# A change to a kernel

A Trainium2 kernel in raw Bass. Each change is traced through the code before it is run; then its result is given, and at the end why.

## The inputs

From the reference program:

~~~python
D_MODEL = 2048
BATCH = 1
SEQ = 128
DEPTH = 2
DEC_BATCH = 1
DEC_SEQ = 512
PAST_LEN = 128
GRID_W = 64
QBLOCK = 128
CHUNK = 128
ROPE_THETA = 10000.0
EPS = 1e-6
A_GROUPS = 8
A_GROUP_CH = 128
A_WIDTH = A_GROUPS * A_GROUP_CH
B_HEADS = 8
B_KV_HEADS = 2
B_HEAD_DIM = 128
B_GROUP = B_HEADS // B_KV_HEADS
B_WIDTH = B_HEADS * B_HEAD_DIM
B_KV_WIDTH = B_KV_HEADS * B_HEAD_DIM
IN0_WIDTH = 3 * A_WIDTH + 2 * B_WIDTH + 2 * B_KV_WIDTH
OUT0_WIDTH = A_WIDTH + B_WIDTH
C_HEADS = 16
C_QK_DIM = 64
C_V_DIM = 2 * C_QK_DIM
C_QK_WIDTH = C_HEADS * 2 * C_QK_DIM
C_V_WIDTH = C_HEADS * C_V_DIM
IN1_WIDTH = 2 * C_QK_WIDTH + 2 * C_V_WIDTH
LAMBDA_INIT_1 = 0.8 - 0.6 * math.exp(-0.3 * 1)
kernel_name = "hybrid_gmlp_gqa_diffattn_dit_step"
F32 = jnp.float32
_drawn_inputs = setup_inputs
def setup_inputs(seed: int = 0) -> dict:
    key = jax.random.key(seed)
    ks = jax.random.split(key, 32)
    D = D_MODEL
    def nrm(k, shape, s):
        return jax.random.normal(k, shape, F32) * s
    return {
        "x_prompt": nrm(ks[0], (BATCH, SEQ, D), 1.0),
        "x_sample": nrm(ks[1], (DEC_BATCH, DEC_SEQ, D), 1.0),
        "cache_k0": nrm(ks[2], (DEC_BATCH, PAST_LEN, B_KV_HEADS, B_HEAD_DIM), 1.0),
        "cache_v0": nrm(ks[3], (DEC_BATCH, PAST_LEN, B_KV_HEADS, B_HEAD_DIM), 1.0),
        "cache_k1": nrm(ks[4], (DEC_BATCH, PAST_LEN, C_HEADS, 2, C_QK_DIM), 1.0),
        "cache_v1": nrm(ks[5], (DEC_BATCH, PAST_LEN, C_HEADS, C_V_DIM), 1.0),
        "c": nrm(ks[6], (DEC_BATCH, D), 1.0),
        "c_ctx": nrm(ks[7], (D,), 1.0),
        "w_ada0": nrm(ks[8], (D, 3 * D), D ** -0.5),
        "b_ada0": nrm(ks[9], (3 * D,), 0.02),
        "norm_g0": 1.0 + nrm(ks[10], (D,), 0.02),
        "w_in0": nrm(ks[11], (D, IN0_WIDTH), D ** -0.5),
        "w_s0": nrm(ks[12], (A_GROUPS, CHUNK, CHUNK), CHUNK ** -0.5),
        "b_s0": nrm(ks[13], (A_GROUPS, CHUNK), 0.02),
        "q_norm_g0": 1.0 + nrm(ks[14], (B_HEAD_DIM,), 0.02),
        "k_norm_g0": 1.0 + nrm(ks[15], (B_HEAD_DIM,), 0.02),
        "w_out0": nrm(ks[16], (OUT0_WIDTH, D), OUT0_WIDTH ** -0.5),
        "w_ada1": nrm(ks[17], (D, 3 * D), D ** -0.5),
        "b_ada1": nrm(ks[18], (3 * D,), 0.02),
        "norm_g1": 1.0 + nrm(ks[19], (D,), 0.02),
        "w_in1": nrm(ks[20], (D, IN1_WIDTH), D ** -0.5),
        "lambda_q1": nrm(ks[21], (C_QK_DIM,), 0.1),
        "lambda_k1": nrm(ks[22], (C_QK_DIM,), 0.1),
        "lambda_q2": nrm(ks[23], (C_QK_DIM,), 0.1),
        "lambda_k2": nrm(ks[24], (C_QK_DIM,), 0.1),
        "subln_g1": 1.0 + nrm(ks[25], (C_V_DIM,), 0.02),
        "w_out1": nrm(ks[26], (C_V_WIDTH, D), C_V_WIDTH ** -0.5),
        "final_g": 1.0 + nrm(ks[27], (D,), 0.02),
    }
def setup_inputs(seed=0):
    import zlib
    import numpy as np
    out = dict(_drawn_inputs(seed))
    spreads = {}
    factors = {'cache_k0': 6.216,
     'cache_v0': 5.251,
     'norm_g0': 3.244,
     'b_s0': 6.481,
     'q_norm_g0': 8.0,
     'k_norm_g0': 2.832,
     'norm_g1': 3.269,
     'lambda_q1': 8.0,
     'lambda_k1': 8.0,
     'lambda_q2': 2.668,
     'subln_g1': 30.908,
     'final_g': 7.99,
     'cache_k1': 8.0,
     'cache_v1': 8.0}
    for name, (base, spread) in spreads.items():
        noise = np.random.default_rng([zlib.crc32(name.encode()), seed]).standard_normal(out[name].shape)
        drawn = base * np.exp(spread * noise) if base else spread * noise
        out[name] = jnp.asarray(drawn.astype(out[name].dtype))
    for name, factor in factors.items():
        out[name] = (out[name] * factor).astype(out[name].dtype)
    return out
~~~

## The kernel

This version passes the check below. Parts that the changes do not touch are left out, as marked.

~~~python
import math
from contextlib import ExitStack
import concourse.bass as bass
from concourse import mybir
F32 = mybir.dt.float32
F32R = mybir.dt.float32r
I32 = mybir.dt.int32
ACT = mybir.ActivationFunctionType
ALU = mybir.AluOpType
AX_X = mybir.AxisListType.X
P = 128
D = 2048
KT = D // P
NC = 512
TS, TT = 4, 5
NTOK = TT * P
EPS = 1e-6
UNITS = KT // 2
RAW = 4
ADA = 4
RING = 4
AHEAD = 2
FEED = 2
# ... lines 24 to 44 stand in the diff
ADA_AT = {u: n for n, (kind, u) in enumerate(FIRST_A) if kind == "ada"}
W_AT = [FIRST_A.index(("w", j)) for j in range(8)]
# ... lines 47 to 75 left out
def kernel_program(nc, a, outs):
# ... lines 77 to 79 left out
    with ctx:
        def sb(name, shape, dt=F32):
            return ctx.enter_context(nc.sbuf_tensor(name, shape, dt))
        def sem(name):
            return ctx.enter_context(nc.semaphore(name))
# ... lines 85 to 88 left out
        ada_raw = raw[:, RAW * 2 * NC:(RAW * 2 + ADA) * NC].rearrange("p (i n) -> p i n", n=NC)
        w_hi = sb("w_hi", [P, RING, NC], F32R)
        w_lo = sb("w_lo", [P, RING, NC], F32R)
        stage = sb("stage", [P, TT, NC])
        tables = sb("tables", [P, 2 * TS * P])
        rope_c = tables[:, 0:TS * P]
        rope_s = tables[:, TS * P:2 * TS * P]
# ... lines 96 to 105 stand in the diff
        gq = sb("gq", [P, P])
        gk = sb("gk", [P, P])
        gsub = sb("gsub", [P, P])
        bsT = sb("bsT", [P, 8])
        small = sb("small", [P, 96])
        work = sb("work", [P, 3 * D])
# ... lines 112 to 126 left out
        rope_a = sb("rope_a", [P, TS * P])
        qT = [sb("qT_hi", [P, NTOK], F32R), sb("qT_lo", [P, NTOK], F32R)]
        q_low = [sb("q_low_hi", [P, NTOK], F32R), sb("q_low_lo", [P, NTOK], F32R)]
        kT = [sb("kT_hi", [P, NTOK + P], F32R), sb("kT_lo", [P, NTOK + P], F32R)]
# ... lines 131 to 137 stand in the diff
                  blk[1], stage]
        x_old = blk[0]
        gate_b = work[:, 2 * TT * NC:(2 * TT + 2) * NC].rearrange("p (k n) -> p k n", k=2)
        gate_bias = rope_a[:, :]
        ws_t = sb("ws_t", [P, 1024])
        third = sb("third", [P, 640])
# ... lines 144 to 150 stand in the diff
        junk = wT[0][:, 0:2, :].rearrange("p k q -> p (k q)")
        ssq = sb("ssq", [P, 20])
        rstd = sb("rstd", [P, TT])
# ... lines 154 to 156 left out
        ps = ctx.enter_context(nc.psum_tensor("ps", [P, 8, NC], F32))
        TURN = 5
        SC = 6
        MOD = 6
        MOD_ROWS = (7, 5)
# ... lines 162 to 167 stand in the diff
        o_d = [dram("o0", (TT, P, D)), dram("o1", (TT, P, D))]
        kn_d = dram("kn", (L0.heads, P, P))
        x_d = dram("x1", (TT, P, D))
        x2_d = dram("x2", (TT, P, D))
        w_landed = [sem(f"w_landed{i}") for i in range(RAW)]
        raw_taken = sem("raw_taken")
# ... lines 174 to 178 left out
        w_hi_ready = sem("w_hi_ready")
        w_lo_ready = sem("w_lo_ready")
        w_used = sem("w_used")
        acc_ready = sem("acc_ready")
# ... lines 183 to 190 left out
        setup_in = sem("setup_in")
        setup_act = sem("setup_act")
        setup_dve = sem("setup_dve")
        ada0_taken = sem("ada0_taken")
        ada0_read = sem("ada0_read")
# ... lines 196 to 201 stand in the diff
        o_in = [sem(f"o_in{n}") for n in range(2)]
        g_in = sem("g_in")
        tanh_done = sem("tanh_done")
        src_ready = sem("src_ready")
        turn_ready = sem("turn_ready")
        turn_mid = sem("turn_mid")
# ... lines 208 to 249 left out
                self.o_stored = s("o_stored")
                self.o_free = s("o_free")
# ... lines 252 to 257 stand in the diff
            if u in ADA_B:
                b = ADA_B.index(u)
                eng.wait_ge(spare_landed[b % 2], 16 * (b // 2 + 1))
            else:
                eng.wait_ge(w_landed[ADA_AT[u] % RAW], 16 * (ADA_AT[u] // RAW + 1))
# ... lines 263 to 268 left out
        def _(sp):
            def load_ada(part, tiles):
                m, name, col = part
                w = a[name].rearrange("(t p) n -> t p n", p=P)
                for kt in tiles:
                    if kt >= ADA or not isinstance(m, int) or m > 0:
# ... lines 275 to 284 stand in the diff
                        load_ada(tail, (12 + 2 * i, 13 + 2 * i))
# ... lines 286 to 316 stand in the diff
                    name, col = "w_ada0", (m // 2 + m % 2 * 4) * NC
                else:
                    name, i, col = "w_in0", u, 4096
                sp.dma_start(dst, unit(name, i)[:, :, col:col + NC]).then_inc(landed, 16)
                for x in setup_at.get(n, ()):
                    sp.dma_start(*setup[x]).then_inc(setup_in, 16)
            def shift_scale(m):
# ... lines 324 to 334 stand in the diff
            with sp.Fori(0, 6) as i:
                load_chunk(i + C_P0, "w_in0", i * NC, ada=shift_scale(i + 2), tail=shift_scale(i + 1))
# ... lines 337 to 356 left out
            for t in range(TT):
                y = y_sample[0][t * P:(t + 1) * P, :] if t < TS else y_prompt[0]
                sp.wait_ge(fin_ready, t + 1)
                sp.dma_start(y[:, 3 * NC:4 * NC], last_x[3][:, t, :]).then_inc(fin_stored, 16)
                sp.wait_ge(fin_scaled, t + 1)
                sp.dma_start(y[:, 2 * NC:3 * NC], last_x[2][:, t, :]).then_inc(fin_stored, 16)
                sp.dma_start(y[:, 0:2 * NC].rearrange("p (j n) -> p j n", j=2), halves[:, :, t, :]).then_inc(
# ... lines 364 to 375 left out
        pace1g = Pace([x * 6 // 5 for x in AT1], SLOTS)
# ... lines 377 to 384 stand in the diff
                return W_AT[kt // 2] % RAW
            return kt // 2 % RAW
        def wait_slot_used(eng, c, kt):
            k = kt - RING
            if k >= 0:
                eng.wait_ge(w_used, c * 15 + (k + 1 + W_CREDIT))
            elif k == -1:
                eng.wait_ge(acc_ready, c * 5 + ACC_CREDIT)
            else:
                eng.wait_ge(w_used, (c - 1) * 15 + (KT + k + 1 + W_CREDIT))
        def attention_pe(pe, L, h, order=None, tiles=()):
# ... lines 396 to 402 left out
            def turn(q, blocks):
# ... lines 404 to 495 left out
        def _(pe):
            def feed_turn(F, kt):
                if kt % 4 == 0:
                    pe.wait_ge(src_ready, 4 * F + kt // 4 + 1)
                if kt > 0 and F % 2 == 0:
                    pe.wait_ge(turn_mid, 8 * F + kt)
                elif kt > 0:
                    pe.wait_ge(turn_free, 16 * F + kt)
                for t in range(TT):
                    last = nc.tensor.transpose(ps[:, TURN + t // TS, t % TS * P:(t % TS + 1) * P],
                                               block_tile(F, kt // 4, t)[:, kt % 4 * P:(kt % 4 + 1) * P], ident)
                last.then_inc(turn_ready, 1)
            def project_tile(c, n, kt, step=None, F=None):
# ... lines 509 to 539 left out
            def project_chunk(c, n, step=None, F=None, by_tiles=False):
# ... lines 541 to 546 left out
                for kt in range(BY_TILES if by_tiles else KT):
                    if F is not None and kt + FEED < KT:
                        feed_turn(F, kt + FEED)
                        if kt == 0:
                            run_idle(3)
# ... lines 552 to 577 stand in the diff
                    pe.wait_ge(ada0_read, m // 2)
                for x in range(4):
                    at = m % 2 * 8 + 2 * x
                    last = nc.tensor.matmul(ps[:, MOD_ROWS[0], at:at + 2], rows[m % 2][:, x * P:(x + 1) * P],
                                            sel_col, start=True, stop=True)
                last.then_inc(ada0_done, 1)
# ... lines 584 to 607 left out
            def finish(steps):
                for _ in steps:
# ... lines 610 to 637 stand in the diff
                steps = attention_pe(pe, L0, i, order, tiles)
# ... lines 639 to 680 left out
        def square_out(act, h):
            act.wait_ge(S[1].t_free, h * L1.n_bank + 1)
            for t in range(TT):
                last = nc.scalar.activation(squares[1][:, t, :], o_head[:, t, :], ACT.Square,
                                            accum_out=small[:, 40 + t:41 + t])
            last.then_inc(S[1].squared, 1)
        def attention_act(act, L, h, order=None, last_head=False):
            s = S[L.n]
            NT, NS = L.n_turn, L.n_scores
            def turn(r, pieces):
                act.wait_ge(s.t_ready, h * NT + (r + 1))
                for (c0, c1), dst, *rows in pieces:
                    r0, r1, to, scale = rows or (0, P, 0, 1.0)
                    dst, src = dst[to:to + r1 - r0, :], ps[r0:r1, turn_bank(r), c0:c1]
# ... lines 695 to 766 left out
        def _(act):
            def split_hi(c, kt):
                i = kt // 2
                if isinstance(c, int) and c == C_L0:
                    act.wait_ge(w_landed[W_AT[i] % RAW], 16 * (W_AT[i] // RAW + 1))
                else:
                    act.wait_ge(w_landed[i % RAW],
                                (c - C_L0) * 16 * (UNITS // RAW) + 16 * (i // RAW + 1 + len(ADA_AT) // RAW))
                wait_slot_used(act, c, kt)
                nc.scalar.copy(w_hi[:, kt % RING, :], w_raw[:, w_at(c, kt), kt % 2, :]).then_inc(w_hi_ready, 1)
# ... lines 777 to 785 left out
            def evacuate(c, n, step=None):
                act.wait_ge(stage_free, n + 1)
                for t in range(TT):
                    act.wait_ge(acc_ready, c * 5 + (t + 1 + ACC_CREDIT))
                    nc.scalar.copy(stage[:, t, :], ps[:, t, :]).then_inc(acc_free, 1)
# ... lines 791 to 793 left out
            def evacuate_gate(c, n):
                act.wait_ge(stage_free, n + 1)
                for t in range(TT):
                    act.wait_ge(acc_ready, c * 5 + (t + 1 + ACC_CREDIT))
                    nc.scalar.activation(stage[:, t, :], ps[:, t, :], ACT.Tanh, scale=0.5).then_inc(tanh_done, 1)
            def feed_hi(F, kt):
                if F % 2 == 0:
# ... lines 801 to 807 stand in the diff
                return lambda kt: feed_hi(F, kt + FEED) if kt + FEED < KT else None
            def square_tile(n, m):
                act.drain()
                act.wait_ge(out_done, n * TT + m + 1)
                nc.scalar.activation(junk, stage[:, m, :], ACT.Square,
                                     accum_out=ssq[:, bass.ds((n % 4) * TT + m, 1)]).then_inc(sq_done, 1)
            def stepper(steps, pace, n=0):
                def beside(kt):
# ... lines 816 to 818 left out
            def finish(steps):
                for _ in steps:
                    pass
            act.wait_ge(columns_in, 16)
# ... lines 823 to 857 stand in the diff
            with act.Fori(0, 2) as i:
                split_chunk(i + (C_L0 + 1))
                evacuate(i + (C_L0 + 1), i + 1)
# ... lines 861 to 907 left out
            with act.Fori(0, 3) as g:
                steps = chain(attention_act(act, L1, g * 4 + x) for x in range(4))
                for n in range(3):
# ... lines 911 to 913 left out
                    rows = stepper(steps, pace1, n)
# ... lines 915 to 935 left out
        def rsqrt(dve, x, r, t):
            for _ in rsqrt_parts(dve, x, r, t):
                pass
            dve.drain()
# ... lines 940 to 1131 left out
        def _(dve):
            def split_lo(c, kt):
                dve.wait_ge(w_hi_ready, c * KT + (kt + 1))
                nc.vector.tensor_tensor(w_lo[:, kt % RING, :], w_raw[:, w_at(c, kt), kt % 2, :],
                                        w_hi[:, kt % RING, :].bitcast(F32), ALU.subtract).then_inc(w_lo_ready, 1)
# ... lines 1137 to 1164 left out
            def ada_columns(n, l, i, bank=MOD_ROWS[0]):
                dve.wait_ge(mod_ready, n + 1)
                nc.vector.tensor_tensor(modcol[l][:, bass.ds(i * 4, 4), :],
                                        ps[:, bank, 0:8].rearrange("p (k c) -> p k c", c=2),
# ... lines 1169 to 1178 stand in the diff
                    at = 4 * b + 16 * m
                    last = nc.vector.tensor_tensor(modcol[0][:, at:at + 4, :],
                                                   ps[:, MOD_ROWS[0], m * 8:m * 8 + 8].rearrange("p (k c) -> p k c", c=2),
                                                   vcol[:, 64 + at:68 + at].unsqueeze(2).to_broadcast([P, 4, 2]), ALU.add)
                last.then_inc(ada0_read, 1)
                dve.drain()
                scale = modcol[0][:, 16 + 4 * b:20 + 4 * b, :]
                nc.vector.scalar_tensor_tensor(scale, scale, 1.0,
                                               vcol[:, 32 + 4 * b:36 + 4 * b].unsqueeze(2).to_broadcast([P, 4, 2]),
                                               ALU.add, ALU.mult)
# ... lines 1189 to 1202 left out
            def row_norms(t0=0, t1=TT):
                dve.drain()
                nc.vector.tensor_reduce(small[:, 60 + t0:60 + t1],
                                        ssq[:, :].rearrange("p (j t) -> p t j", j=4)[:, t0:t1, :], AX_X, ALU.add)
                dve.drain()
                nc.vector.tensor_scalar(small[:, 65 + t0:65 + t1], small[:, 60 + t0:60 + t1], 1.0 / D, EPS,
                                        ALU.mult, ALU.add)
                dve.drain()
                rsqrt(dve, small[:, 65 + t0:65 + t1], rstd[:, t0:t1], small[:, 70 + t0:70 + t1])
# ... lines 1212 to 1221 stand in the diff
                else:
                    dve.wait_ge(o_in[b % 2], F // 2 * 32 + (b // 2 + 1) * 16)
                    dve.wait_ge(g_in, F // 2 * 64 + (b + 1) * 16)
                    nc.vector.scalar_tensor_tensor(x, stage[:, :, :] if b > 0 else blk[1], 0.5, x, ALU.mult, ALU.mult)
                dve.drain().then_inc(src_ready, 1)
            def feed_lo(F, kt):
                src = h5 if F % 2 == 0 else turned
                dve.wait_ge(turn_hi, 16 * F + kt + 1)
                nc.vector.tensor_tensor(hT_lo[:, kt, :], src, hT_hi[:, kt, :].bitcast(F32),
# ... lines 1231 to 1239 stand in the diff
            def feed_step(F, k):
                if k == 0:
# ... lines 1242 to 1252 left out
            def stepper(steps, pace, n=0, first=None, ada=None, tiles=EVEN_TILES, second=None):
                def beside(kt):
# ... lines 1255 to 1265 left out
            def finish(steps):
                for _ in steps:
                    pass
            dve.sem_inc(acc_free, 5)
            dve.sem_inc(mod_free, 1)
# ... lines 1271 to 1298 stand in the diff
                    nc.vector.tensor_tensor(lam4[:, 2 * k, :], lam4[:, 2 * k, :], lam4[:, 2 * k + 1, :], ALU.mult)
                dve.drain()
                nc.vector.tensor_reduce(small[:, 8:10], lam4[:, :, :].rearrange("p (a b) d -> p a b d", b=2)[:, :, 0, :],
                                        AX_X, ALU.add)
                nc.vector.tensor_scalar(gsub[:, :], gsub[:, :], 1.0 - LAMBDA_INIT, None, ALU.mult)
                nc.vector.tensor_scalar(gq[:, :], gq[:, :], L0.scale, None, ALU.mult)
                dve.drain().then_inc(setup_dve, 1)
            def lambda_full():
                dve.wait_ge(setup_act, 2)
# ... lines 1308 to 1343 stand in the diff
            first_norm = norm_head(dve, 0)
# ... lines 1345 to 1472 left out
        def _(pool):
            def wait(s, value):
                pool.wait_ge(s, value)
                pool.sem_inc(pool_passed, 1)
# ... lines 1477 to 1542 left out
            def free_stage(n):
                wait(stage_stored, n * 16 + 16)
                pool.sem_inc(stage_free, 1)
# ... lines 1546 to 1553 left out
            def store_spatial(t, buf):
                wait(sp_free, t * 2 + 2)
                o = o_d[0][t] if isinstance(t, int) else o_d[0][bass.ds(t, 1)].squeeze(0)
                pool.dma_start(o[:, 0:1024], buf[:, 1024:2048]).then_inc(sp_stored, 16)
            pool.sem_inc(stage_free, 1)
            for s in S:
# ... lines 1560 to 1571 stand in the diff
                pool.dma_start(slot(F, b)[:, TS, :], prompt[:, cols]).then_inc(x_in[b % 2], 16)
# ... lines 1573 to 1578 left out
            wait(tables_in, 16 * 3)
# ... lines 1580 to 1613 left out
            def load_old(src, j):
                col = bass.ds(j * NC, NC)
                pool.dma_start(x_old[:, 0:TS, :], src[0][:, :, col]).then_inc(xo_in, 16)
                pool.dma_start(x_old[:, TS, :], src[1][:, col]).then_inc(xo_in, 16)
            load_spatial(3, sp_bufs[0], sp_in)
            load_bias(0, 0)
            wait(S[0].v_split, 8)
            load_spatial(4, sp_bufs[1], sp_last_in)
            store_spatial(3, sp_bufs[0])
            wait(sp_stored, 64)
            pool.sem_inc(stage_free, 1)
            store_spatial(4, sp_bufs[1])
            wait(sp_stored, 80)
            load_y(0, 0)
            wait(S[0].t_ready, 80)
            load_g(0, 0)
            store_stage(10, z_at(0, 10))
            def feed_y(l, F):
# ... lines 1632 to 1638 stand in the diff
                    load_g(l, b)
# ... lines 1640 to 1646 stand in the diff
                    pool.dma_start(t[:, :], a["rope"][1, n]).then_inc(copied, 16)
                for g in range(2):
                    pool.dma_start(new_k0[0][:, g, :], kn_d[4 * g]).then_inc(copied, 16)
                pool.dma_start(new_v0[0].rearrange("t h d -> t (h d)"), z_d[0][0, :, TS, 256:512]).then_inc(copied, 16)
            def results1():
                for g in range(4):
                    heads = slice(4 * g, 4 * g + 4)
                    pool.dma_start(new_k1[0][:, heads].rearrange("t h m d -> t (h m d)"),
                                   z_d[1][3 * g + 1, :, TS, :]).then_inc(copied, 16)
                    pool.dma_start(new_v1[0][:, heads].rearrange("t h d -> t (h d)"),
                                   z_d[1][3 * g + 2, :, TS, :]).then_inc(copied, 16)
                pool.drain()
                for j in range(4):
                    pool.dma_start(last_g[j], a["final_g"][j * NC:(j + 1) * NC].unsqueeze(0).to_broadcast([P, NC])).then_inc(
                        fg_in, 16)
            def output(l, F, n0, s0, src, dst):
# ... lines 1663 to 1671 left out
                dst = dst.rearrange("t p d -> p t d")
# ... lines 1673 to 1685 left out
                else:
                    pool.dma_start(last_x[2], x2_d.rearrange("t p d -> p t d")[:, :, 2 * NC:3 * NC]).then_inc(
                        fin_in[2], 16)
                    wait(ada_taken, 16 * KT)
                    for k in range(2):
                        wait(w_lo_ready, C_END * KT - 2 + 2 * k)
# ... lines 1692 to 1694 left out
                wait(xo_free, n0 + 4)
                store_stage(s0 + 3, dst[:, :, 3 * NC:4 * NC])
            x1 = (x_d.rearrange("t p d -> p t d")[:, 0:TS, :], x_d[TS])
            output(0, 1, 0, 11, x0, x_d)
# ... lines 1699 to 1705 stand in the diff
                store_stage(15 + n, z_at(1, n))
# ... lines 1707 to 1712 left out
            def head1(h, first=False, v=True):
# ... lines 1714 to 1719 left out
                wait(S[1].pv_ready, h * 3 + 1)
# ... lines 1721 to 1735 left out
            wait(gb_free, 4)
            load_bias(1, 0)
            wait(S[1].v_split, 16)
# ... lines 1739 to 1741 left out
            wait(S[1].t_ready, 160)
# ... lines 1743 to 1745 left out
            wait(fin_stored, 16 * 3 * TT)
            wait(copied, 16 * 13)
def shape_constants():
    import numpy as np
# ... lines 1750 to 1757 stand in the diff
    for l, dk in enumerate((128, 64)):
        half = dk // 4
        freqs = np.float32(10000.0) ** (-np.arange(half, dtype=np.float32) / np.float32(half))
        cols = []
# ... lines 1762 to 1770 left out
def column_inputs(inputs):
    import numpy as np
# ... lines 1773 to 1779 stand in the diff
        "w_ada0", "b_ada0", "w_in0", "q_norm_g0", "k_norm_g0", "w_out0",
# ... lines 1781 to 1799 left out
~~~

## The check

Each version is built for the chip and then run in the instruction-level simulator with its race detector on. The run must end, and the outputs must be finite and agree with the reference within bounds. A version can fail by a data race, a semaphore race, a deadlock, NaN or inf, wrong values, a read of memory that it has not written, or a refusal by the build. The simulator fills memory that was never written with NaN and refuses most reads of bytes that still belong to an earlier tile.

## Change 1, to the kernel above

~~~diff
--- before.py
+++ after.py
@@ -24,21 +24,19 @@
 BY_TILES = 12
 W_CREDIT = RING
 ACC_CREDIT = 1
-N_SETUP = 1 + 3 + 4 + 1
+N_SETUP = 3 + 4 + 1
 LAMBDA_INIT = 0.8 - 0.6 * math.exp(-0.3)
 N_ADA0 = 64
-X_AFTER = (2, 10, 16, 22)
-FEED_AT = (34, 44, 54)
-SPLIT = [u for u in range(N_ADA0) if u % 2 == 0]
-PLAIN = [u for u in range(N_ADA0) if u not in SPLIT]
-PLAIN_CHUNK = len(PLAIN) // 8
-C_L0 = 2 * len(SPLIT) // KT
+N_PAIRS = N_ADA0 // 2
+COLUMNS_AFTER = {4 * m + 5: m for m in range(7)}
+PROJECT_AFTER = {8 * b + 11 + x: 4 * b + x for b in range(3) for x in range(4)}
+C_L0 = 0
 C_P0 = C_L0 + 3
 C_O0 = C_P0 + 8
 C_L1 = C_O0 + 4
 C_O1 = C_L1 + 16
 C_END = C_O1 + 4
-W_UNIT_AFTER = {63: (0, 1), 64: (2, 3, 4, 5, 6, 7)}
+W_UNIT_AFTER = {16 * b + 7 + 4 * x: (2 * b + x,) for b in range(4) for x in range(2)}
 FIRST = [x for u in range(N_ADA0) for x in [("ada", u)] + [("w", j) for j in W_UNIT_AFTER.get(u + 1, ())]]
 ADA_B = [u for u in range(60) if u % 6 in (1, 3)]
 FIRST_A = [x for x in FIRST if x[0] == "w" or x[1] not in ADA_B]
@@ -96,10 +94,10 @@
         consts = sb("consts", [P, 258])
         ident = consts[:, 0:128]
         ones = consts[:, 128:256]
-        sel_col = consts[0:4, 256:258]
+        sel_col = consts[:, 256:258]
         vcol = sb("vcol", [P, P])
         ada_sum = sb("ada_sum", [P, 2, NC])
-        rows = [ada_sum[0:4, n, :] for n in range(2)]
+        rows = [ada_sum[:, n, :] for n in range(2)]
         cond = sb("cond", [P, 4 * KT])
         cond4 = cond[:, :].rearrange("p (k c) -> p k c", c=4)
         modcol = [sb(f"modcol{l}", [P, 32, 2]) for l in range(2)]
@@ -131,7 +129,6 @@
         vv = [sb("v_hi", [P, TT + 1, P], F32R), sb("v_lo", [P, TT + 1, P], F32R)]
         wT = [sb("wT_hi", [P, 5, 256], F32R), sb("wT_lo", [P, 5, 256], F32R)]
         oT = sb("oT", [P, 256])
-        cst = wT[1][:, 0, :]
         blk = [work[:, n * TT * NC:(n + 1) * TT * NC].rearrange("p (t n) -> p t n", t=TT) for n in range(2)]
         last_x = [raw[:, 0:TT * NC].rearrange("p (t n) -> p t n", t=TT),
                   raw[:, TT * NC:2 * TT * NC].rearrange("p (t n) -> p t n", t=TT),
@@ -144,7 +141,7 @@
         first_map = [weights[:, u, :] for u in range(TS)] + [wts_p]
         second_map = [third] * TS + [ws_t[:, 640:768]]
         last_g = [rope_c[:, :], rope_s[:, :], ws_t[:, 0:NC], ws_t[:, NC:2 * NC]]
-        last_block = [ada_raw[:, t, :] for t in range(TS)] + [rope_a[:, :]]
+        last_x0 = ada_raw.rearrange("p i n -> p (i n)")
         sp_bufs = [stage[:, 0:4, :].rearrange("p t n -> p (t n)"), work[:, 0:D]]
         h5 = work[:, 5120:5120 + NTOK]
         lam4 = work[:, 5760:6016].rearrange("p (n d) -> p n d", n=4)
@@ -162,6 +159,9 @@
         def turn_bank(r):
             return {1: SC, 2: SC + 1}.get(r, TURN)
         turned = ps[:, TURN:TURN + 2, :].rearrange("p a b -> p (a b)")[:, 0:NTOK]
+        ADA0_ROW = 5
+        x_square = [ps[:, 2 * n:2 * n + 2, :].rearrange("p a b -> p (a b)")[:, 0:NTOK] for n in range(2)]
+        root_wide = x_square[0]
         def dram(name, shape):
             return nc.dram_tensor(name, shape, F32, kind="Internal").ap()
         z_d = [dram("z0", (11, P, TT, NC)), dram("z1", (16, P, TT, NC))]
@@ -196,6 +196,12 @@
         ada0_done = sem("ada0_done")
         row_taken = sem("row_taken")
         x0_in = [sem(f"x0_in{b}") for b in range(4)]
+        consts_in = sem("consts_in")
+        square_taken = sem("square_taken")
+        squares_summed = sem("squares_summed")
+        sums_ready = sem("sums_ready")
+        roots_ready = sem("roots_ready")
+        roots_wide = sem("roots_wide")
         sq_done = sem("sq_done")
         out_done = sem("out_done")
         x_in = [sem(f"x_in{n}") for n in range(2)]
@@ -252,6 +258,15 @@
         S = [AttnSems(0), AttnSems(1)]
         block = ctx.enter_context(nc.Block())
         spare = [at[:, :].rearrange("p (k n) -> p k n", n=NC) for at in (ws_t, tables)]
+        x0_blocks = [work[:, 0:4 * NTOK], work[:, 4 * NTOK:8 * NTOK], stage[:, :, :].rearrange("p t n -> p (t n)")]
+        def x0_at(kt):
+            if kt < 12:
+                at = x0_blocks[kt // 4][:, kt % 4 * NTOK:(kt % 4 + 1) * NTOK]
+            elif kt < 15:
+                at = last_x0[:, (kt - 12) * NTOK:(kt - 11) * NTOK]
+            else:
+                return rope_a[:, :], last_x0[:, 3 * NTOK:3 * NTOK + P]
+            return at[:, 0:TS * P], at[:, TS * P:NTOK]
         def ada0_buffer(u):
             return spare[ADA_B.index(u) % 2] if u in ADA_B else w_raw[:, ADA_AT[u] % RAW, :, :]
         def wait_ada0_landed(eng, u):
@@ -275,10 +290,20 @@
                         sp.wait_ge(ada_taken, m * KT + (kt + 1 - ADA))
                         sp.sem_inc(raw_taken, 1)
                     sp.dma_start(ada_raw[:, kt % ADA, :], w[kt][:, bass.ds(col, NC)]).then_inc(ada_landed[kt % ADA], 16)
+            def wait_raw_taken(at):
+                held, v = FIRST_A[at]
+                if held == "w":
+                    sp.wait_ge(w_lo_ready, C_L0 * KT + 2 * v + 2)
+                else:
+                    sp.wait_ge(ada0_taken, v + 1)
+                sp.sem_inc(raw_taken, 1)
             def load_chunk(c, name, col, ada=None, tail=None):
                 for i in range(UNITS):
-                    sp.wait_ge(w_lo_ready, c * KT + (2 * i + 2 - 2 * RAW))
-                    sp.sem_inc(raw_taken, 1)
+                    if isinstance(c, int) and c == C_L0 + 1 and i < RAW:
+                        wait_raw_taken(len(FIRST_A) - RAW + i)
+                    else:
+                        sp.wait_ge(w_lo_ready, c * KT + (2 * i + 2 - 2 * RAW))
+                        sp.sem_inc(raw_taken, 1)
                     sp.dma_start(w_raw[:, i % RAW, :, :], unit(name, i)[:, :, bass.ds(col, NC)]).then_inc(
                         w_landed[i % RAW], 16)
                     if i < 2 and tail is not None:
@@ -286,31 +311,30 @@
                     if i >= 2 and ada is not None:
                         load_ada(ada, (2 * i - 4, 2 * i - 3))
             sp.dma_start(vcol[:, :], a["columns"]).then_inc(columns_in, 16)
-            setup = [(consts[:, :], a["layout"]), (gq[:, :], a["q_norm_g0"].unsqueeze(0).to_broadcast([P, P])),
+            sp.dma_start(consts[:, :], a["layout"]).then_inc(consts_in, 16)
+            for b in range(3):
+                sp.dma_start(x0_blocks[b], a["tokens"][:, b * 4 * NTOK:(b + 1) * 4 * NTOK]).then_inc(x0_in[b], 16)
+            for dst, c0, c1 in ((last_x0[:, 0:3 * NTOK], 12 * NTOK, 15 * NTOK), (rope_a[:, :], 15 * NTOK, 15 * NTOK + TS * P),
+                                (last_x0[:, 3 * NTOK:3 * NTOK + P], 15 * NTOK + TS * P, 16 * NTOK)):
+                sp.dma_start(dst, a["tokens"][:, c0:c1]).then_inc(x0_in[3], 16)
+            setup = [(gq[:, :], a["q_norm_g0"].unsqueeze(0).to_broadcast([P, P])),
                      (gk[:, :], a["k_norm_g0"].unsqueeze(0).to_broadcast([P, P])),
                      (gsub[:, :], a["subln_g1"].unsqueeze(0).to_broadcast([P, P])),
                      (bsT[:, :], a["spatial_bias"])]
             for n, name in enumerate(("lambda_q1", "lambda_k1", "lambda_q2", "lambda_k2")):
                 setup.append((lam4[:, n, :], a[name].unsqueeze(0).to_broadcast([P, 64])))
-            setup_at = {n: (n - 2,) for n in range(2, 11)}
+            setup_at = {n: (n - 2,) for n in range(2, 10)}
             for n, (kind, u) in enumerate(FIRST):
                 if kind == "ada" and u in ADA_B:
                     b = ADA_B.index(u)
                     if b >= 2:
-                        sp.wait_ge(ada0_taken, PLAIN.index(ADA_B[b - 2]) + 1)
+                        sp.wait_ge(ada0_taken, ADA_B[b - 2] + 1)
                         sp.sem_inc(raw_taken, 1)
                     dst, landed = spare[b % 2], spare_landed[b % 2]
                 else:
                     at = FIRST_A.index((kind, u))
                     if at >= RAW:
-                        held, v = FIRST_A[at - RAW]
-                        if held == "w":
-                            sp.wait_ge(w_lo_ready, C_L0 * KT + 2 * v + 2)
-                        elif v in SPLIT:
-                            sp.wait_ge(w_lo_ready, 2 * SPLIT.index(v) + 2)
-                        else:
-                            sp.wait_ge(ada0_taken, PLAIN.index(v) + 1)
-                        sp.sem_inc(raw_taken, 1)
+                        wait_raw_taken(at - RAW)
                     dst, landed = w_raw[:, at % RAW, :, :], w_landed[at % RAW]
                 if kind == "ada":
                     m, i = u // UNITS, u % UNITS
@@ -324,11 +348,11 @@
                 return m + A1, "w_ada1", m * NC
             def gate(l, j):
                 return j + (G0, G1)[l], f"w_ada{l}", j * NC + 2 * D
-            sp.wait_ge(ada0_taken, len(PLAIN))
+            sp.wait_ge(ada0_taken, N_ADA0)
             sp.sem_inc(raw_taken, 1)
             for dst, src in ((rope_c, a["rope"][0, 0]), (rope_s, a["rope"][0, 1]), (ws_t[:, :], a["spatial_weights"])):
                 sp.dma_start(dst, src).then_inc(tables_in, 16)
-            sp.wait_ge(turn_ready, KT)
+            sp.wait_ge(turn_mid, KT)
             sp.sem_inc(raw_taken, 1)
             load_chunk(C_L0 + 1, "w_in0", 3072, ada=shift_scale(0))
             load_chunk(C_L0 + 2, "w_in0", 3584, ada=shift_scale(1), tail=shift_scale(0))
@@ -377,8 +401,6 @@
         def slot(F, b):
             return blk[(b + (F == 2)) % 2]
         def block_tile(F, b, t):
-            if F == 0 and b >= 2:
-                return stage[:, t, :] if b == 2 else last_block[t]
             return slot(F, b)[:, t, :]
         def w_at(c, kt):
             if isinstance(c, int) and c == C_L0:
@@ -552,26 +574,29 @@
                     project_tile(c, n, kt, step, F)
                 if by_tiles:
                     project_tiles(c, n, step)
-            def ada0_unit(u):
-                m = u // UNITS
-                if u % UNITS == 0 and m >= 2:
+            def square_sums():
+                pe.wait_ge(squares_summed, 1)
+                for t in range(TT):
+                    last = nc.tensor.matmul(ps[:, MOD_ROWS[0], 16 + t:17 + t], third[:, t * P:(t + 1) * P], ones[:, 0:1],
+                                            start=True, stop=True)
+                last.then_inc(sums_ready, 1)
+            def spread_roots():
+                pe.wait_ge(roots_ready, 1)
+                for c0, c1 in ((0, TS * P), (TS * P, NTOK)):
+                    last = nc.tensor.matmul(root_wide[:, c0:c1], ones, third[:, c0:c1], start=True, stop=True)
+                last.then_inc(roots_wide, 1)
+            def ada0_pair(i):
+                m = i // 4
+                if i % 4 == 0 and m >= 2:
                     pe.wait_ge(row_taken, m - 1)
-                if u in PLAIN:
+                for u in (2 * i, 2 * i + 1):
                     wait_ada0_landed(pe, u)
-                for k in range(2):
-                    kt = u % UNITS * 2 + k
-                    if u in SPLIT:
-                        tile = 2 * SPLIT.index(u) + k
-                        pe.wait_ge(w_lo_ready, tile + 1)
-                        for w in (w_hi, w_lo):
-                            last = nc.tensor.matmul(ps[:, m % 2, :], cst[:, kt * 4:kt * 4 + P], w[:, tile % RING, :],
-                                                    start=(kt == 0 and w is w_hi), stop=False)
-                        last.then_inc(*((acc_ready, 5) if tile % KT == KT - 1 else (w_used, 1)))
-                    else:
-                        last = nc.tensor.matmul(ps[:, m % 2, :], oT[:, kt * 4:kt * 4 + P], ada0_buffer(u)[:, k, :],
-                                                start=False, stop=(kt == KT - 1))
-                if u in PLAIN:
-                    last.then_inc(ada0_taken, 1)
+                for j in range(4):
+                    kt = i % 4 * 4 + j
+                    last = nc.tensor.matmul(ps[32 * j:32 * j + 32, ADA0_ROW + m % 2, :], oT[:, 2 * kt:2 * kt + 32],
+                                            ada0_buffer(2 * i + j // 2)[:, j % 2, :], start=(i % 4 == 0), stop=(i % 4 == 3))
+                    if j % 2 == 1:
+                        last.then_inc(ada0_taken, 1)
             def ada0_finish(m):
                 pe.wait_ge(row_taken, m + 1)
                 if m >= 2:
@@ -610,28 +635,20 @@
                     pass
             pe.sem_inc(w_used, W_CREDIT)
             pe.sem_inc(acc_ready, ACC_CREDIT)
-            beside = {}
-            for m in range(7):
-                beside[8 * m + 10 if m else 16] = [("finish", m)]
-            for b in range(3):
-                for x in range(4):
-                    beside.setdefault(FEED_AT[b] + 2 * x, []).append(("turn", 4 * b + x))
-            beside.setdefault(63, []).append(("turn", 12))
+            pe.wait_ge(consts_in, 16)
             pe.wait_ge(setup_dve, 1)
-            for u in range(N_ADA0):
-                ada0_unit(u)
-                for kind, x in beside.get(u + 1, ()):
-                    if (kind, x) == ("finish", 0):
-                        pe.wait_ge(setup_in, 16 * N_SETUP)
-                    if kind == "finish":
-                        ada0_finish(x)
-                    else:
-                        feed_turn(0, x)
+            square_sums()
+            for i in range(N_PAIRS):
+                ada0_pair(i)
+                if i == 1:
+                    spread_roots()
+                if i + 1 in COLUMNS_AFTER:
+                    ada0_finish(COLUMNS_AFTER[i + 1])
+                if i + 1 in PROJECT_AFTER:
+                    project_tile(C_L0, 0, PROJECT_AFTER[i + 1], F=0)
             ada0_finish(7)
-            for kt in range(KT):
+            for kt in range(12, KT):
                 project_tile(C_L0, 0, kt, F=0)
-                if kt < 3:
-                    feed_turn(0, 13 + kt)
             project_chunk(C_L0 + 1, 1)
             project_chunk(C_L0 + 2, 2, finish_at(2, 0, False))
             def pair0(i, pace, order=None, tiles=(), ada=True):
@@ -801,7 +818,7 @@
                     act.wait_ge(turn_mid, 8 * F + kt + 1)
                     src = h5
                 else:
-                    act.wait_ge(turn_ready, 16 * F + kt + 1)
+                    act.wait_ge(turn_ready, 16 * F + (kt - 15))
                     src = turned
                 nc.scalar.copy(hT_hi[:, kt, :], src).then_inc(turn_hi, 1)
             def feed_beside(F):
@@ -823,35 +840,24 @@
             nc.scalar.activation(small[:, 64:96], vcol[:, 0:32], ACT.Tanh, scale=0.5).then_inc(setup_act, 1)
             act.sem_inc(S[0].s_exp, 1)
             act.sem_inc(S[1].s_exp, 1)
-            def split_ada(u):
-                wait_ada0_landed(act, u)
-                for k in range(2):
-                    tile = 2 * SPLIT.index(u) + k
-                    wait_slot_used(act, tile // KT, tile % KT)
-                    nc.scalar.copy(w_hi[:, tile % RING, :], ada0_buffer(u)[:, k, :]).then_inc(w_hi_ready, 1)
-            def square_block(b):
-                act.wait_ge(x0_in[b], 32)
-                for t in range(TT):
-                    act.drain()
-                    nc.scalar.activation(junk, block_tile(0, b, t), ACT.Square,
-                                         accum_out=ssq[:, b * TT + t:b * TT + t + 1]).then_inc(sq_done, 1)
-            for u in range(N_ADA0):
-                if u in SPLIT:
-                    split_ada(u)
-                if u - 6 in X_AFTER:
-                    square_block(X_AFTER.index(u - 6))
-                if u == 24:
-                    act.wait_ge(setup_dve, 2)
-                    nc.scalar.activation(small[:, 10:12], small[:, 8:10], ACT.Exp).then_inc(setup_act, 1)
-                for b, at in enumerate(FEED_AT):
-                    if u - at in (1, 3, 5, 7):
-                        feed_hi(0, 4 * b + (u - at) // 2)
-            for kt in range(4):
-                split_hi(C_L0, kt)
-            for kt in range(4, KT):
-                if kt < 8:
-                    feed_hi(0, kt + 8)
-                split_hi(C_L0, kt)
+            def square_x(kt):
+                if kt % 4 == 0:
+                    act.wait_ge(x0_in[kt // 4], 48 if kt == 12 else 16)
+                if kt >= 2:
+                    act.wait_ge(square_taken, kt - 1)
+                for x, (c0, c1) in zip(x0_at(kt), ((0, TS * P), (TS * P, NTOK))):
+                    last = nc.scalar.activation(x_square[kt % 2][:, c0:c1], x, ACT.Square)
+                last.then_inc(sq_done, 1)
+            for kt in range(KT):
+                square_x(kt)
+            act.sem_inc(sq_done, 4 * TT - KT)
+            act.wait_ge(setup_dve, 2)
+            nc.scalar.activation(small[:, 10:12], small[:, 8:10], ACT.Exp).then_inc(setup_act, 1)
+            for b in range(4):
+                for kt in range(4 * b, 4 * b + 4):
+                    split_hi(C_L0, kt)
+                for kt in range(4 * b, 4 * b + 4):
+                    feed_hi(0, kt)
             for kt in range(AHEAD):
                 split_hi(C_L0 + 1, kt)
             evacuate(C_L0, 0)
@@ -1169,10 +1175,10 @@
                                         vcol[:, bass.ds(i * 4 + (64 + 32 * l), 4)].unsqueeze(2).to_broadcast([P, 4, 2]),
                                         ALU.add).then_inc(mod_free, 1)
             def ada0_row(m):
-                dve.wait_ge(ada0_taken, PLAIN_CHUNK * (m + 1))
+                dve.wait_ge(ada0_taken, UNITS * (m + 1))
                 if m >= 2:
                     dve.wait_ge(ada0_done, m - 1)
-                nc.vector.tensor_copy(rows[m % 2], ps[0:4, m % 2, :]).then_inc(row_taken, 1)
+                nc.vector.tensor_copy(rows[m % 2], ps[:, ADA0_ROW + m % 2, :]).then_inc(row_taken, 1)
             def ada0_columns(b):
                 dve.wait_ge(ada0_done, 2 * b + 2)
                 for m in range(2):
@@ -1212,10 +1218,7 @@
             def feed_block(F, b):
                 x = slot(F, b)
                 if F % 2 == 0:
-                    if F == 0:
-                        dve.wait_ge(x0_in[b], 32)
-                    else:
-                        dve.wait_ge(x_in[b % 2], (b // 2 + 1) * 32)
+                    dve.wait_ge(x_in[b % 2], (b // 2 + 1) * 32)
                     for t in range(TT):
                         y = block_tile(F, b, t)
                         nc.vector.tensor_scalar(y, y, rstd[:, t:t + 1], None, ALU.mult)
@@ -1231,9 +1234,10 @@
                                         ALU.subtract).then_inc(turn_free, 1)
             def feed_mid(F, k):
                 dve.drain()
-                dve.wait_ge(turn_ready, 16 * F + k + 1)
+                if F > 0:
+                    dve.wait_ge(turn_ready, 16 * F + (k - 15))
                 for cond, (c0, c1) in enumerate(((0, TS * P), (TS * P, NTOK))):
-                    nc.vector.tensor_scalar(h5[:, c0:c1], turned[:, c0:c1],
+                    nc.vector.tensor_scalar(h5[:, c0:c1], turned[:, c0:c1] if F > 0 else x0_at(k)[cond],
                                             modcol[F // 2][:, 16 + k, cond:cond + 1],
                                             modcol[F // 2][:, k, cond:cond + 1], ALU.mult, ALU.add)
                 dve.drain().then_inc(turn_mid, 1)
@@ -1271,28 +1275,49 @@
             for s in S:
                 dve.sem_inc(s.t_free, 1)
                 dve.sem_inc(s.w_ready, 1)
-            nc.vector.memset(cst[:, 0:4 * KT + P].bitcast(F32), 0.0)
             nc.vector.memset(oT[:, :], 0.0)
             dve.wait_ge(setup_act, 1)
             nc.vector.scalar_tensor_tensor(small[:, 32:64], small[:, 64:96], 1.0, vcol[:, 0:32], ALU.add, ALU.mult)
             dve.drain()
             nc.vector.tensor_scalar(small[:, 32:64], small[:, 32:64], 0.5, None, ALU.mult)
             dve.drain()
-            parts = cst[:, 0:4 * KT].rearrange("p (k q) -> p k q", q=4)
             for k in range(2):
                 x = small[:, 32 + 16 * k:48 + 16 * k]
                 nc.vector.tensor_copy(cond4[:, :, 2 * k], x)
-                nc.vector.tensor_copy(oT[:, 0:4 * KT].rearrange("p (k q) -> p k q", q=4)[:, :, 2 * k], x)
-                nc.vector.tensor_copy(parts[:, :, 2 * k], x)
-                dve.drain()
-                nc.vector.tensor_tensor(parts[:, :, 2 * k + 1], x, parts[:, :, 2 * k].bitcast(F32), ALU.subtract)
+                nc.vector.tensor_copy(oT[:, 0:2 * KT].rearrange("p (k q) -> p k q", q=2)[:, :, k], x)
             dve.drain().then_inc(setup_dve, 1)
-            def split_ada(u):
-                for k in range(2):
-                    tile = 2 * SPLIT.index(u) + k
-                    dve.wait_ge(w_hi_ready, tile + 1)
-                    nc.vector.tensor_tensor(w_lo[:, tile % RING, :], ada0_buffer(u)[:, k, :],
-                                            w_hi[:, tile % RING, :].bitcast(F32), ALU.subtract).then_inc(w_lo_ready, 1)
+            def add_square(kt):
+                dve.drain()
+                dve.wait_ge(sq_done, kt + 1)
+                x = x_square[kt % 2]
+                if kt == 0:
+                    last = nc.vector.tensor_copy(third[:, :], x)
+                else:
+                    last = nc.vector.tensor_tensor(third[:, :], third[:, :], x, ALU.add)
+                last.then_inc(square_taken, 1)
+                if kt == KT - 1:
+                    dve.drain().then_inc(squares_summed, 1)
+            def x0_roots():
+                dve.wait_ge(sums_ready, 1)
+                nc.vector.tensor_scalar(small[:, 65:65 + TT], ps[:, MOD_ROWS[0], 16:16 + TT], 1.0 / D, EPS, ALU.mult, ALU.add)
+                dve.drain()
+                rsqrt(dve, small[:, 65:65 + TT], rstd[:, :], small[:, 70:70 + TT])
+                nc.vector.tensor_tensor(third[:, :].rearrange("p (t q) -> p t q", t=TT),
+                                        ident.unsqueeze(1).to_broadcast([P, TT, P]),
+                                        rstd[:, :].unsqueeze(2).to_broadcast([P, TT, P]), ALU.mult)
+                dve.drain().then_inc(roots_ready, 1)
+            def x0_norm(b):
+                if b < 3:
+                    parts = [(x0_blocks[b], 4)]
+                else:
+                    parts = [(last_x0[:, 0:3 * NTOK], 3)]
+                for x, n in parts:
+                    x = x.rearrange("p (k t) -> p k t", k=n)
+                    nc.vector.tensor_tensor(x, x, root_wide.unsqueeze(1).to_broadcast([P, n, NTOK]), ALU.mult)
+                if b == 3:
+                    for x, (c0, c1) in zip(x0_at(15), ((0, TS * P), (TS * P, NTOK))):
+                        nc.vector.tensor_tensor(x, x, root_wide[:, c0:c1], ALU.mult)
+                dve.drain().then_inc(src_ready, 1)
             def lambda_sums():
                 dve.wait_ge(setup_in, 16 * N_SETUP)
                 for k in range(2):
@@ -1308,36 +1333,24 @@
                 nc.vector.tensor_tensor(small[:, 12:13], small[:, 11:12], small[:, 10:11], ALU.subtract)
                 dve.drain()
                 nc.vector.tensor_scalar(small[:, 12:13], small[:, 12:13], -LAMBDA_INIT, None, ALU.add)
-            for u in range(N_ADA0):
-                if u in SPLIT:
-                    split_ada(u)
-                if u % 8 == 0 and u > 0:
-                    ada0_row(u // 8 - 1)
-                if u == 31:
-                    dve.wait_ge(sq_done, 4 * TT)
-                    row_norms()
-                    feed_block(0, 0)
-                if u == 22:
-                    lambda_sums()
-                if u == 30:
-                    lambda_full()
-                if u in (21, 37, 53):
-                    ada0_columns((21, 37, 53).index(u))
-                for b, at in enumerate(FEED_AT):
-                    if u - at in (1, 3, 5, 7):
-                        feed_mid(0, 4 * b + (u - at) // 2)
-                        feed_lo(0, 4 * b + (u - at) // 2)
-                    if u - at == 9:
-                        feed_block(0, b + 1)
-            for kt in range(4):
-                split_lo(C_L0, kt)
-            ada0_row(7)
-            ada0_columns(3)
-            for kt in range(4, KT):
-                if kt < 8:
-                    feed_mid(0, kt + 8)
-                    feed_lo(0, kt + 8)
-                split_lo(C_L0, kt)
+            dve.wait_ge(consts_in, 16)
+            for kt in range(KT):
+                add_square(kt)
+            x0_roots()
+            lambda_sums()
+            dve.wait_ge(roots_wide, 1)
+            for b in range(4):
+                x0_norm(b)
+            lambda_full()
+            for b in range(4):
+                ada0_row(2 * b)
+                for kt in range(4 * b, 4 * b + 4):
+                    split_lo(C_L0, kt)
+                ada0_row(2 * b + 1)
+                ada0_columns(b)
+                for kt in range(4 * b, 4 * b + 4):
+                    feed_mid(0, kt)
+                    feed_lo(0, kt)
             for kt in range(AHEAD):
                 split_lo(C_L0 + 1, kt)
             split_chunk(C_L0 + 1, lambda kt: ada_tile(A1, kt))
@@ -1560,12 +1573,6 @@
                 pool.sem_inc(s.o_free, 1)
             xs = a["x_sample"][0].rearrange("(t p) d -> t p d", p=P)
             x0 = (xs.rearrange("t p d -> p t d"), a["x_prompt"][0])
-            for b in range(4):
-                wait(ada0_taken, X_AFTER[b] // 2)
-                cols = slice(b * NC, (b + 1) * NC)
-                at = (blk[0], blk[1], stage, ada_raw)[b]
-                pool.dma_start(at[:, 0:TS, :], x0[0][:, :, cols]).then_inc(x0_in[b], 16)
-                pool.dma_start(block_tile(0, b, TS), x0[1][:, cols]).then_inc(x0_in[b], 16)
             def load_x(F, b, sample, prompt):
                 cols = slice(b * NC, (b + 1) * NC)
                 pool.dma_start(slot(F, b)[:, 0:TS, :], sample[:, :, cols]).then_inc(x_in[b % 2], 16)
@@ -1632,7 +1639,7 @@
                 for b in range(1, 4):
                     wait(src_ready, 4 * F + b)
                     if b >= 2:
-                        wait(turn_ready, 16 * F + 4 * (b - 1))
+                        wait(turn_ready, 16 * F + (4 * b - 20))
                     load_y(l, b)
                     if b == 1:
                         wait(stage_stored, (10 if l == 0 else 30) * 16 + 16)
@@ -1640,7 +1647,7 @@
                     if b == 1:
                         store_head(L1 if l else L0, 15 if l else 7)
                         free_head(L1 if l else L0, 15 if l else 7)
-                wait(turn_ready, 16 * F + 12)
+                wait(turn_ready, 16 * F - 4)
             def results0():
                 wait(kn_stored, 16 * 8)
                 for t, n in ((rope_c, 0), (rope_s, 1)):
@@ -1699,7 +1706,7 @@
             load_x(2, 1, *x1)
             free_stage(14)
             for b in (2, 3):
-                wait(turn_ready, 32 + 4 * (b - 1))
+                wait(turn_ready, 16 + 4 * (b - 1))
                 load_x(2, b, *x1)
             wait(copied, 16 * 5)
             for n in range(2):
@@ -1750,8 +1757,8 @@
     layout = np.zeros((P, 258), np.float32)
     layout[:, 0:128] = np.eye(P, dtype=np.float32)
     layout[:, 128:256] = 1.0
-    layout[0:2, 256] = 1.0
-    layout[2:4, 257] = 1.0
+    layout[0::32, 256] = 1.0
+    layout[1::32, 257] = 1.0
     rope = np.zeros((2, 2, P, TS * P), np.float32)
     tok = np.arange(TS * P)
     pos = [(tok // 64).astype(np.float32), (tok % 64).astype(np.float32)]
@@ -1773,7 +1780,9 @@
     rows = [inputs["c"], inputs["c_ctx"], inputs["norm_g0"], inputs["norm_g1"], inputs["b_ada0"][0:2 * D],
             inputs["b_ada1"][0:2 * D]]
     columns = np.concatenate([np.asarray(x).reshape(-1, P) for x in rows]).T
+    tokens = np.concatenate([np.asarray(inputs["x_sample"])[0], np.asarray(inputs["x_prompt"])[0]]).T
     return {"columns": np.ascontiguousarray(columns),
+            "tokens": np.ascontiguousarray(tokens.reshape(KT, P, NTOK).transpose(1, 0, 2).reshape(P, KT * NTOK)),
             "spatial_bias": np.ascontiguousarray(np.asarray(inputs["b_s0"]).T),
             "spatial_weights": np.ascontiguousarray(np.asarray(inputs["w_s0"]).transpose(2, 0, 1).reshape(P, 1024))}
 _INS = ["x_prompt", "x_sample", "cache_k0", "cache_v0", "cache_k1", "cache_v1",
~~~

### Trace

1. The hunks, in diff order.
- Constants: `C_L0` 4→0, new `N_PAIRS`, `COLUMNS_AFTER`, `PROJECT_AFTER`, a changed `W_UNIT_AFTER`; `N_SETUP` 8.
- Buffers: `sel_col` and `rows` go to 128 partitions; `cst` leaves; `last_x0` views `ada_raw`.
- PSUM: `ADA0_ROW` 5; `x_square` in banks 0-3; `root_wide` in banks 0-1.
- Semaphores: `consts_in`, `square_taken`, `squares_summed`, `sums_ready`, `roots_ready`, `roots_wide`.
- SP: x0 loads, `wait_raw_taken`, and `turn_mid` in place of `turn_ready`.
- PE: `square_sums`, `spread_roots`, `ada0_pair`, a new schedule.
- ACT: `square_x`, `act.sem_inc(sq_done, 4 * TT - KT)`, a split/feed loop by blocks.
- DVE: `add_square`, `x0_roots`, `x0_norm`, a new order.
- Pool: x0 loads removed; `turn_ready` counts lowered by 16.
- Host: new `layout` rows and `tokens`.

2. x0 space. Blocks 0 and 1 fill work 0:2560 and 2560:5120; h5 starts at 5120 and lam4 at 5760. Block 2 is stage, 5*512 = 2560. `last_x0` holds 1920+128 = 2048 = 4*512 columns, and `rope_a` takes the other 512 of tile 15. The three DMAs into `x0_in[3]` give 48, and ACT waits 48 at kt 12. No overlap.

3. Does `ada0_pair` add up correctly? kt = i%4*4+j, stationary `oT[:, 2*kt:2*kt+32]`, last columns 30:62, all written by the memset and copies. Output rows 32j and 32j+1 are the two conditions; the other rows are finite surplus. The layout has ones at `0::32` and `1::32`, so the 128-row selection adds four quadrants. `start=(i % 4 == 0)` occurs once per quadrant; the Trainium skill's PSUM page says that a first matmul clears only its bank × quadrants, so the four groups of a bank are independent. Starts 0/32/64/96 are legal column tiles. Sound.

4. Banks 5/6. Row m waits `ada0_taken` 8(m+1); each pair gives two increments, 8 per chunk, 64 in all. Chunk m waits `row_taken` m-1, so the bank's previous row m-2 has been copied. Finish m waits `row_taken` m+1. In bank 7 the sums use columns 16:21 and the rows 0:16; `ada0_finish(0)` waits row 0, which DVE copies after `x0_roots` has read. No collision.

5. Does the raw ring lock up? `ADA_B` has 20 units, `FIRST_A` 44+8 = 52 entries, 13 per slot. `W_AT` = 5, 8, 17, 21, 30, 34, 43, 46.
First: u=11 (index 9) waits w0, `w_lo_ready` 2; DVE reaches it after row 0, units 0-7, all sent.
Middle: w3 (index 21) waits w2, count 6, that is split 5, which needs tile 1 used at i+1=12, units to 23, sent before w3. Row 2 needs the same 24 units.
Last: u=62 (index 50) waits w7, count 16; split 15 needs tile 11, at i+1=30, units to 59, sent. Row 7 and tiles 12-15 follow.
PE tile 4b at 8b+11 comes after `ada0_finish(2b+1)` at 8b+9, which `ada0_columns(b)` needs. No cycle.

6. Next chunk. For i<4 `wait_raw_taken(48+i)` names units 60-63, slots 0-3. ACT then waits 32+16*(1+11) = 16*14, the fourteenth load of the slot. `wait_slot_used` at c=0: kt 0 needs 2, kt 2 needs 4, the credit is 4; kt 3 needs `acc_ready` 1, the credit. Agrees.

7. `turn_ready`. F=1, kt=0 now waits 1, the first transpose made. Feed_y at b=2 waits 16+8-20 = 4, the end 12, load_x 16+4(b-1) with F=1's 16 before it. `src_ready` still gets 4 and `turn_mid` 16 in F=0. Agrees.

8. Roots. `third` is 640 wide; with `ones[:, 0:1]` each matmul puts 128 token sums in one column. DVE replaces `third` only after `sums_ready`. `ones` times the diagonal spreads rstd over partitions; 0:512 and 512:640 stay in banks 0 and 1. DVE reads one PSUM operand and one SBUF operand. The project tiles that overwrite banks 0-1 need the lo tiles that DVE makes after its norms. `consts_in` covers `ident` on DVE and PE. Sound.

9. Squares ping-pong. ACT at kt waits `square_taken` kt-1, so `x_square[kt%2]` has been read for kt-2. DVE waits `sq_done` kt+1: 1 at kt 0, 8 at kt 7, 16 at kt 15. By themselves these are right.

10. The increment after them. ACT runs
`square_x(15)`: `act.wait_ge(square_taken, 14)`, two activations, `last.then_inc(sq_done, 1)`; then `act.sem_inc(sq_done, 4 * TT - KT)`, which is 4.
Could the 4 arrive before the activations complete? `square_taken` 14 means that tiles 0-13 are summed; squares 14 and 15 may both be in flight. No drain and no wait lies between the last activation and the `sem_inc`. The PSUM page of the Trainium skill states that semaphore operations are executed on the sequencer, which waits only for dispatch of earlier engine instructions, and that a trailing increment is not a completion signal. So `sq_done` can go 14→18, or 15→19, while square 15 is being written.

11. The consumer. DVE's `dve.wait_ge(sq_done, kt + 1)` needs 15 at kt 14 and 16 at kt 15. With 18 or 19 both pass; DVE would then read `x_square[1]`, banks 2-3, while ACT writes them. Does anything else order them? `dve.drain()` is DVE's own; `square_taken` runs the other way. ACT's later `act.wait_ge(setup_dve, 2)` comes after the `sem_inc`. So the waits for 15 and 16 can be met by different increments, the activation's or the sequencer's. Other credits such as `pe.sem_inc(w_used, W_CREDIT)` precede the engine increments of their semaphore, and the `raw_taken` increments follow a wait; this one follows pending engine increments.

12. Remaining places. `setup_at` covers 8 setup entries and `N_SETUP` is 8. `setup_dve` 2 comes from `lambda_sums`, before ACT's Exp. `tables` and `ws_t` are reloaded after `ada0_taken` 64. `ada_raw` is reused after `turn_mid` 16, when every x0 tile has been read. The declaration of `tokens` as a kernel input lies partly in lines left out.

13. Weighing. Ring, banks, counts and arithmetic close. The one fault found is step 10: an undrained `sem_inc` on `sq_done` that can satisfy DVE's waits for 15 and 16. It depends on how the simulator times a sequencer increment behind a running activation, but a race detector need not see the bad order happen. The same gap could be reported as a data race on banks 2-3; the ambiguous semaphore comes first. Forecast: semaphore race, with a fair chance of passing if the increment is held to ACT's completion order.

Verdict before the run: it fails with a semaphore race (chance of passing: 42 in 100).

### Result

The version failed with a semaphore race.

~~~text
SemaphoreRace: DVE (I-12284) waits for semaphore $143 sq_done >= 15, which can be met by Activation (I-9396) (incremented it to 15) and also by Activation (I-9400) (incremented it to 20): on hardware the wait may pass after either.
~~~

## Trying a fix

Step 10 found it: I-9396 is square 14, raising sq_done to 15; I-9400 is the trailing act.sem_inc of 4, raising it to 20. DVE I-12284 is add_square(14). The credit must follow DVE's last wait; square_taken at KT proves that, and no other printed credit trails unfinished increments.

~~~diff
--- before.py
+++ after.py
@@ -851,4 +851,5 @@
             for kt in range(KT):
                 square_x(kt)
+            act.wait_ge(square_taken, KT)
             act.sem_inc(sq_done, 4 * TT - KT)
             act.wait_ge(setup_dve, 2)
~~~

DVE's sixteenth square_taken increment follows its waits for sq_done 15 and 16, so the credit of 4 can meet neither. DVE needs nothing later from ACT to reach it, so no cycle arises, and sq_done still ends at 20. The remaining risk is a second fault hidden behind this early stop: the reworked ring, PSUM sharing or a later wait in left-out lines. Chance of passing: 77 in 100.

The patched version passed the check.

The run confirms that holding the credit until `square_taken` 16 closes the race, with no second fault in the simulator; the patched version was not run on a chip. The patch cures the fault. It holds back no later work of ACT, since ACT waits next for `setup_dve` 2, which DVE raises in `lambda_sums`, after its last square. Moving the `sem_inc` below that wait would do as well (not run). The try's sentence that the credit must follow DVE's last wait is too strict: it may instead follow the increments that the waits count, as with an `act.wait_ge(sq_done, KT)` before it (not run).

## Why change 1 failed

A wait for at least a count is safe from an increment it did not count when that increment is ordered after the wait, or after the increments it counted. The old order gave neither: by the PSUM page of the Trainium skill, semaphore operations follow dispatch, not completion. On a chip DVE may read an `x_square` half early or while ScalarE writes it, a bank collision or stale squares (not run). Before the change all 20 increments came from squares and one wait took all 20.

The trace in hindsight. The forecast was right. Step 10 decided it: the undrained `sem_inc` behind the last activation; step 11 carried it to DVE's waits. The recounts hold: the 44+8 entries of `FIRST_A`, `W_AT` 5, 8, 17, 21, 30, 34, 43, 46, the fourteenth load at 16*14, and `turn_ready` 1 and 4 for F=1. Step 11 is incomplete: after 14→18 an early kt 14 read would touch `x_square[0]`, banks 0-1, as well. The result settles step 13's doubt between a semaphore race and a data race for the checker. Step 12 left the `tokens` declaration to unprinted lines; the patched version runs with it.

To carry over. When a change adds a bulk `sem_inc` to bring a semaphore to a later user's base, check whether it follows engine increments that a consumer still waits for; held until the consumer has signalled that it is past its last such wait, or until those increments have themselves arrived, it cannot stand in for one of them.
